# Start-up reordering: x loaded in column halves after the first weight chunk, transposes split in two, bias-line work moved later

A Trainium2 kernel in raw Bass, reviewed for correctness before it was run.

## The reference

~~~python
import numpy as np
import jax, jax.numpy as jnp
from jax import lax
D_MODEL = 1024
BATCH = 1
SEQ = 512
DEPTH = 1
CHUNK = 64
HEAD_DIM = 64
N_HEADS_SB = 8
N_HEADS_CA = 8
D_SB = N_HEADS_SB * HEAD_DIM
D_CA = N_HEADS_CA * HEAD_DIM
D_MIX = D_SB + D_CA
QUERY_BLOCK = 128
LEFT_CHUNKS = 8
BAND = (LEFT_CHUNKS + 1) * CHUNK
REL_CLIP = 128
N_GROUPS = 4
EXPERTS_PER_GROUP = 8
TOP_K = 2
D_EXPERT = 256
LN_EPS = 1e-5
DEEPNORM_ALPHA = (2.0 * DEPTH) ** 0.25
DEEPNORM_BETA = (8.0 * DEPTH) ** -0.25
kernel_name = "hybrid_stickbreak_chunkrel_hmoe_deepnorm"
def layer_norm(x, g, b):
    xf = x.astype(jnp.float32)
    mu = jnp.mean(xf, axis=-1, keepdims=True)
    var = jnp.mean(jnp.square(xf - mu), axis=-1, keepdims=True)
    return ((xf - mu) * lax.rsqrt(var + LN_EPS)).astype(x.dtype) * g + b
def stick_breaking_attention(q, k, v):
    seq = q.shape[2]
    scale = HEAD_DIM ** -0.5
    outs = []
    for start in range(0, seq, QUERY_BLOCK):
        end = start + QUERY_BLOCK
        qb = q[:, :, start:end]
        kp = k[:, :, :end]
        vp = v[:, :, :end]
        z = jnp.einsum('bhqd,bhkd->bhqk', qb, kp).astype(jnp.float32) * scale
        t_pos = start + jnp.arange(QUERY_BLOCK)[:, None]
        s_pos = jnp.arange(end)[None, :]
        causal = s_pos < t_pos
        log_fail = jnp.where(causal, jax.nn.log_sigmoid(-z), 0.0)
        between = lax.cumsum(log_fail, axis=3, reverse=True) - log_fail
        w = jnp.where(causal, jnp.exp(jax.nn.log_sigmoid(z) + between), 0.0)
        outs.append(jnp.einsum('bhqk,bhkd->bhqd', w.astype(v.dtype), vp))
    return jnp.concatenate(outs, axis=2)
def chunked_rel_attention(q, k, v, rel_bias):
    b, h, s, dh = q.shape
    nc = s // CHUNK
    scale = HEAD_DIM ** -0.5
    qc = q.reshape(b, h, nc, CHUNK, dh)
    def band(t):
        t = t.reshape(b, h, nc, CHUNK, dh)
        tp = jnp.pad(t, ((0, 0), (0, 0), (LEFT_CHUNKS, 0), (0, 0), (0, 0)))
        return jnp.concatenate([tp[:, :, i:i + nc] for i in range(LEFT_CHUNKS + 1)], axis=3)
    kb, vb = band(k), band(v)
    scores = jnp.einsum('bhcqd,bhckd->bhcqk', qc, kb).astype(jnp.float32) * scale
    rel = np.arange(CHUNK)[:, None] + LEFT_CHUNKS * CHUNK - np.arange(BAND)[None, :]
    rel_idx = np.clip(rel, -REL_CLIP, REL_CLIP) + REL_CLIP
    bias = rel_bias[:, rel_idx].astype(jnp.float32)
    chunk_ok = (np.arange(nc)[:, None] - LEFT_CHUNKS + np.arange(LEFT_CHUNKS + 1)[None, :]) >= 0
    key_ok = np.repeat(chunk_ok, CHUNK, axis=1)
    scores = scores + bias[None, :, None]
    scores = jnp.where(key_ok[None, None, :, None, :], scores, -1e30)
    p = jax.nn.softmax(scores, axis=-1)
    out = jnp.einsum('bhcqk,bhckd->bhcqd', p.astype(v.dtype), vb)
    return out.reshape(b, h, s, dh)
def hybrid_mixer(x, w_in, w_out, rel_bias):
    b, s, _ = x.shape
    proj = x @ w_in
    cuts = list(np.cumsum([D_SB, D_SB, D_SB, D_CA, D_CA]))
    qa, ka, va, qc, kc, vc = jnp.split(proj, cuts, axis=-1)
    def heads(t, n):
        return t.reshape(b, s, n, HEAD_DIM).transpose(0, 2, 1, 3)
    def merge(t):
        return t.transpose(0, 2, 1, 3).reshape(b, s, -1)
    ya = stick_breaking_attention(heads(qa, N_HEADS_SB), heads(ka, N_HEADS_SB), heads(va, N_HEADS_SB))
    yc = chunked_rel_attention(heads(qc, N_HEADS_CA), heads(kc, N_HEADS_CA), heads(vc, N_HEADS_CA), rel_bias)
    y = jnp.concatenate([merge(ya), merge(yc)], axis=-1)
    return y @ w_out
def hierarchical_moe(x, w_group, b_group, w_expert, b_expert, w_gate, w_up, w_down):
    g_logits = (x @ w_group).astype(jnp.float32) + b_group
    g_prob = jax.nn.softmax(g_logits, axis=-1)
    g_gate, g_idx = lax.top_k(g_prob, 1)
    e_logits_all = jnp.einsum('bsd,gde->bsge', x, w_expert).astype(jnp.float32) + b_expert
    e_logits = jnp.take_along_axis(e_logits_all, g_idx[..., None], axis=2)[:, :, 0]
    e_prob = jax.nn.softmax(e_logits, axis=-1)
    e_gate, e_idx = lax.top_k(e_prob, TOP_K)
    e_gate = e_gate / jnp.sum(e_gate, axis=-1, keepdims=True)
    combine = jnp.sum(jax.nn.one_hot(e_idx, EXPERTS_PER_GROUP, dtype=jnp.float32)
                      * e_gate[..., None], axis=2) * g_gate
    group_mask = jax.nn.one_hot(g_idx[..., 0], N_GROUPS, dtype=jnp.float32)
    y = jnp.zeros_like(x)
    for g in range(N_GROUPS):
        cw = (combine * group_mask[..., g:g + 1]).astype(x.dtype)
        hid = jax.nn.silu(jnp.einsum('bsd,edf->bsef', x, w_gate[g])) * jnp.einsum('bsd,edf->bsef', x, w_up[g])
        y = y + jnp.einsum('bsef,efd->bsd', hid * cw[..., None], w_down[g])
    return y
def setup_inputs(seed: int = 0) -> dict:
    key = jax.random.key(seed)
    ks = jax.random.split(key, 16)
    f32 = jnp.float32
    d = D_MODEL
    x = jax.random.normal(ks[0], (BATCH, SEQ, d), f32)
    w_in = jax.random.normal(ks[1], (DEPTH, d, 3 * D_SB + 3 * D_CA), f32) * d ** -0.5
    col_scale = jnp.concatenate([
        jnp.ones((2 * D_SB,), f32), jnp.full((D_SB,), DEEPNORM_BETA, f32),
        jnp.ones((2 * D_CA,), f32), jnp.full((D_CA,), DEEPNORM_BETA, f32)])
    w_in = w_in * col_scale
    w_out = jax.random.normal(ks[2], (DEPTH, D_MIX, d), f32) * D_MIX ** -0.5 * DEEPNORM_BETA
    rel_bias = jax.random.normal(ks[3], (DEPTH, N_HEADS_CA, 2 * REL_CLIP + 1), f32) * 0.1
    ln1_g = 1.0 + 0.01 * jax.random.normal(ks[4], (DEPTH, d), f32)
    ln1_b = 0.01 * jax.random.normal(ks[5], (DEPTH, d), f32)
    w_group = jax.random.normal(ks[6], (DEPTH, d, N_GROUPS), f32) * d ** -0.5
    b_group = 0.01 * jax.random.normal(ks[7], (DEPTH, N_GROUPS), f32)
    w_expert = jax.random.normal(ks[8], (DEPTH, N_GROUPS, d, EXPERTS_PER_GROUP), f32) * d ** -0.5
    b_expert = 0.01 * jax.random.normal(ks[9], (DEPTH, N_GROUPS, EXPERTS_PER_GROUP), f32)
    eshape = (DEPTH, N_GROUPS, EXPERTS_PER_GROUP)
    w_gate = jax.random.normal(ks[10], eshape + (d, D_EXPERT), f32) * d ** -0.5
    w_up = jax.random.normal(ks[11], eshape + (d, D_EXPERT), f32) * d ** -0.5 * DEEPNORM_BETA
    w_down = jax.random.normal(ks[12], eshape + (D_EXPERT, d), f32) * D_EXPERT ** -0.5 * DEEPNORM_BETA
    ln2_g = 1.0 + 0.01 * jax.random.normal(ks[13], (DEPTH, d), f32)
    ln2_b = 0.01 * jax.random.normal(ks[14], (DEPTH, d), f32)
    return {"x": x, "w_in": w_in, "w_out": w_out, "rel_bias": rel_bias,
            "ln1_g": ln1_g, "ln1_b": ln1_b, "w_group": w_group, "b_group": b_group,
            "w_expert": w_expert, "b_expert": b_expert, "w_gate": w_gate, "w_up": w_up,
            "w_down": w_down, "ln2_g": ln2_g, "ln2_b": ln2_b}
def reference(x, w_in, w_out, rel_bias, ln1_g, ln1_b, w_group, b_group, w_expert, b_expert,
              w_gate, w_up, w_down, ln2_g, ln2_b):
    for l in range(DEPTH):
        mix = hybrid_mixer(x, w_in[l], w_out[l], rel_bias[l])
        x = layer_norm(DEEPNORM_ALPHA * x + mix, ln1_g[l], ln1_b[l])
        ffn = hierarchical_moe(x, w_group[l], b_group[l], w_expert[l], b_expert[l],
                               w_gate[l], w_up[l], w_down[l])
        x = layer_norm(DEEPNORM_ALPHA * x + ffn, ln2_g[l], ln2_b[l])
    return x
_drawn_inputs = setup_inputs
def setup_inputs(seed=0):
    import zlib
    import numpy as np
    out = dict(_drawn_inputs(seed))
    spreads = {}
    factors = {'rel_bias': 8.0,
     'ln1_g': 4.53,
     'ln1_b': 4.153,
     'b_group': 8.0,
     'b_expert': 8.0,
     'ln2_g': 5.481,
     'ln2_b': 5.744}
    for name, (base, spread) in spreads.items():
        noise = np.random.default_rng([zlib.crc32(name.encode()), seed]).standard_normal(out[name].shape)
        drawn = base * np.exp(spread * noise) if base else spread * noise
        out[name] = __import__('jax').numpy.asarray(drawn.astype(out[name].dtype))
    for name, factor in factors.items():
        out[name] = (out[name] * factor).astype(out[name].dtype)
    return out
~~~

## The kernel before

This version passed the check below.

Parts that the change does not touch are left out, as marked.

~~~python
from contextlib import ExitStack
import concourse.bass as bass
from concourse import mybir
F32 = mybir.dt.float32
F32R = mybir.dt.float32r
BF16 = mybir.dt.bfloat16
I32 = mybir.dt.int32
ALU = mybir.AluOpType
ACT = mybir.ActivationFunctionType
AX = mybir.AxisListType
P = 128
NEG = -1e30
BIG = 64.0
FAR = 1 << 20
LN_EPS = 1e-5
ds = bass.ds
def build(nc, x, w_in, w_out, rel_bias, ln1_g, ln1_b, w_group, b_group, w_expert, b_expert,
          w_gate, w_up, w_down, ln2_g, ln2_b, out):
    DEPTH, D, _ = w_in.shape
    S = x.shape[1]
    T = S // P
    KD = D // P
    DH = 64
    D_SB = D // 2
    PAIRS_SB = D_SB // P
    PAIRS = D // P
    HEADS_CA = rel_bias.shape[1]
    REL = rel_bias.shape[2]
    CLIP = REL // 2
    G = w_group.shape[2]
    EG = w_expert.shape[3]
    E = G * EG
    F = w_gate.shape[4]
    FB = F // P
    ALPHA = (2.0 * DEPTH) ** 0.25
    SCALE = DH ** -0.5
    SLOTS = 64
    RING = 7
    MOE_PAIRS = E // 2
    LAST = MOE_PAIRS - 1
    assert DEPTH == 1 and T == 4 and KD == 8 and E == 32 and FB == 2 and PAIRS_SB == 4
    CHUNKS_V = KD
    FIRST_QK = CHUNKS_V
    FIRST_OUT = FIRST_QK + 2 * PAIRS
    CHUNKS = FIRST_OUT + KD
    UNITS = T
    W = [(b + 1) * P for b in range(T)]
    h_dram = nc.dram_tensor("h_rows", [S, D], F32).ap()
    y_dram = nc.dram_tensor("expert_rows", [2 * S, D], F32).ap()
    NEAR = 2 * P
    LINE = NEAR + P - 1
    line_dram = nc.dram_tensor("bias_lines", [HEADS_CA, LINE], F32).ap()
    with ExitStack() as ctx:
# ... lines 54 to 66 left out
        def sem(name):
            return ctx.enter_context(nc.semaphore(name))
# ... lines 69 to 99 left out
        top[0] = arena
        xT_hi = sb("xT_hi", [P, KD, S], F32R)
        xT_lo = sb("xT_lo", [P, KD, S], F32R)
        values = sb("values", [P, T, D])
        bias = sb("bias", [P, HEADS_CA, S])
        turned = at("turned", [P, HEADS_CA, NEAR], F32, top[0])
        Z = sb("Z", [P, 2, 2, S])
        fail = sb("fail", [P, 2, 2, S + 2])
# ... lines 108 to 118 left out
        SLOT = (2 * KD * F + FB * D) * 4
        line = at("line", [HEADS_CA, LINE], F32, mask_off)
        rb = at("rb", [HEADS_CA, REL], F32, mask_off + 4096)
        squares_off = top[0]
        squares = sb("squares", [P, 2, D])
# ... lines 124 to 191 left out
        first_diag = at("first_diag", [P, P], F32, spare + 11264)
        last_gate = at("last_gate", [P, 2, 2, T], F32, spare + 10240)
        first_y = at("first_y", [P, T, D], F32, spare + SLOT)
        second_y = at("second_y", [P, T, D], F32, spare + SLOT + T * D * 4)
        gain2 = at("gain2", [P, D], F32, spare + SLOT + 2 * T * D * 4)
        shift2 = at("shift2", [P, D], F32, spare + SLOT + (2 * T + 1) * D * 4)
        squares2 = at("squares2", [P, 2, D], F32, spare + SLOT + (2 * T + 2) * D * 4)
        bank = ctx.enter_context(nc.psum_tensor("bank", [P, 8, 512], F32))
        SC = bank[:, 0:2, :]
        TR = [bank[:, 2, :], bank[:, 3, :]]
        PQ, PK = bank[:, 4, :], bank[:, 5, :]
        YT = [bank[:, 6, :], bank[:, 7, :]]
        XE = bank[:, 6:8, :].rearrange("p b (c s) -> p (b c) s", s=2 * SLOTS)
        GATE = [bank[0:SLOTS, 4 + i, 0:F] for i in range(2)]
        UP = [bank[SLOTS:2 * SLOTS, 4 + i, 0:F] for i in range(2)]
        HT = [bank[:, 2 + i, 0:FB * SLOTS].rearrange("p (b s) -> p b s", b=FB) for i in range(2)]
        DN = [[bank[j * SLOTS:(j + 1) * SLOTS, i, :] for j in range(2)] for i in range(2)]
        s_x = [sem(f"s_x{t}") for t in range(T)]
        s_ident = sem("s_ident")
        s_const = sem("s_const")
        s_rb = sem("s_rb"); s_line = sem("s_line"); s_line_out = sem("s_line_out"); s_bias = sem("s_bias")
        s_bmask = sem("s_bmask")
        s_xT = sem("s_xT"); s_xTh = sem("s_xTh"); s_xTl = sem("s_xTl")
        s_raw = [sem("s_raw0"), sem("s_raw1")]
        s_hi = sem("s_hi"); s_lo = sem("s_lo"); s_vused = sem("s_vused"); s_oused = sem("s_oused")
        s_vout_d = sem("s_vout_d"); s_vout_a = sem("s_vout_a")
        s_pq = sem("s_pq"); s_pk = sem("s_pk"); s_q = sem("s_q"); s_k = sem("s_k")
        s_sc = sem("s_sc")
        s_z = sem("s_z")
        s_fail = sem("s_fail"); s_masked = sem("s_masked"); s_scan = sem("s_scan"); s_one = sem("s_one")
        s_p = sem("s_p"); s_exp = sem("s_exp")
        s_mx = sem("s_mx"); s_nmx = sem("s_nmx"); s_inv = sem("s_inv")
        s_tr = sem("s_tr"); s_wT = sem("s_wT"); s_pv = sem("s_pv")
        s_yTh = sem("s_yTh"); s_yTl = sem("s_yTl")
        s_mix = sem("s_mix")
        s_vec = sem("s_vec"); s_vec2 = sem("s_vec2")
        s_res = sem("s_res"); s_mean = sem("s_mean"); s_centred = sem("s_centred"); s_sq = sem("s_sq")
# ... lines 229 to 251 left out
        s_res1 = sem("s_res1"); s_out = sem("s_out")
        x_v = x.rearrange("a (t p) d -> p (a t) d", p=P)
        out_v = out.rearrange("a (t p) d -> p (a t) d", p=P)
        h_v = h_dram.rearrange("(t p) d -> p t d", p=P)
# ... lines 256 to 261 left out
        def everywhere(row, n):
            return bass.AP(row.tensor, row.offset, [[0, P], [1, n]])
        PLACED = 8
        EARLY_AT = [(PAIRS - 2, 1), (PAIRS - 2, 3), (PAIRS - 1, 0), (PAIRS - 1, 1)]
        BY_PE = T - 2
        def half(h):
            return slice(h * SLOTS, (h + 1) * SLOTS)
        STICK, SOFT = "stick-breaking", "softmax"
        ORDER = list(range(T - 1, -1, -1))
        ALL = PAIRS * UNITS
        FIRST_SOFT = PAIRS_SB * UNITS
        DELAY = 2
        STEPS = 2 * KD // UNITS
        def parts(u):
            i, o = u // UNITS, u % UNITS
            return i, o, ORDER[o], STICK if i < PAIRS_SB else SOFT
        block = ctx.enter_context(nc.Block())
        @block.sync
        def _(sp):
            for t in range(T):
                sp.dma_start(hx[:, t, :], x_v[:, t, :]).then_inc(s_x[t], 16)
            def chunk_free(n):
                if not isinstance(n, int) or n >= 2:
                    sp.wait_ge(s_hi, n - 1)
                    sp.wait_ge(s_lo, n - 1)
            for n in range(CHUNKS_V):
                chunk_free(n)
                src = bass.AP(w_in_v.tensor, w_in_v[:, n, 2 * D_SB:2 * D_SB + 1].offset,
                              [[3 * D, P], [3 * D_SB, 2], [1, D_SB]])
                sp.dma_start(raw[:, n % 2, :].rearrange("p (g j) -> p g j", g=2), src).then_inc(s_raw[n % 2], 16)
            for first_col, first_pair, pairs in ((0, 0, PAIRS_SB), (3 * D_SB, PAIRS_SB, PAIRS - PAIRS_SB)):
                with sp.Fori(0, pairs) as i:
                    for j in range(2):
                        chunk_free(FIRST_QK + 2 * first_pair + j + 2 * i)
                        sp.nop(nofuse=True)
                        src = w_in_v[:, :, ds(first_col + (1 - j) * D_SB + P * i, P)]
                        sp.dma_start(raw[:, j, :].rearrange("p (c m) -> p c m", c=KD), src).then_inc(s_raw[j], 16)
                if first_pair == 0:
                    sp.wait_ge(s_xe0, 1)
                    sp.dma_start(y_dram.rearrange("(n p) d -> p n d", p=P),
                                 xe[:, :].unsqueeze(1).broadcast_to([P, 2 * T, D])).then_inc(s_zero, 16)
                    sp.dma_start(gain_T[:, :], ln1_g[0].rearrange("(p c) -> p c", p=P)).then_inc(s_rw, 16)
                    sp.dma_start(shift_T[:, :], ln1_b[0].rearrange("(p c) -> p c", p=P)).then_inc(s_rw, 16)
                    sp.dma_start(b_route[:, 0:G], everywhere(b_group[0], G)).then_inc(s_rw, 16)
                    sp.dma_start(b_route[:, G:], everywhere(b_expert[0], E)).then_inc(s_rw, 16)
# ... lines 307 to 312 left out
            def expert_matrix(r, e, which):
                one = slice(e, e + 1) if isinstance(e, int) else ds(e, 1)
                if which == 0:
                    sp.dma_start(gate_w[r][:, :, :].rearrange("p c f -> p (c f)"),
                                 w_gate_v[:, one, :].rearrange("p e n -> p (e n)")).then_inc(s_gate_w[r], 16)
                elif which == 1:
                    sp.dma_start(up_w[r][:, :, :].rearrange("p c f -> p (c f)"),
                                 w_up_v[:, one, :].rearrange("p e n -> p (e n)")).then_inc(s_up_w[r], 16)
                else:
                    sp.dma_start(down_w[r][:, :, :],
                                 w_down_v[:, one, :, :].rearrange("p e b d -> p (e b) d")).then_inc(s_down_w[r], 16)
# ... lines 324 to 345 left out
            for t in range(T):
                sp.wait_ge(s_h, t + 1)
                sp.dma_start(h_v[:, t, :], hx[:, t, :]).then_inc(s_hst, 16)
            expert_weights(5, 5)
            sp.wait_ge(s_sq, T)
# ... lines 351 to 353 left out
            with sp.If(n_passes > 1):
# ... lines 355 to 372 left out
                for h in range(2):
                    one = slice(h, h + 1)
                    sp.dma_start(gate_w[h][:, :, :].rearrange("p c f -> p (c f)"),
                                 w_gate_v[:, one, :].rearrange("p e n -> p (e n)")).then_inc(x_again[h], 16)
# ... lines 377 to 408 left out
            for t in range(T):
                sp.wait_ge(s_h, T + t + 1)
                sp.dma_start(out_v[:, t, :], hx[:, t, :]).then_inc(s_out, 16)
            sp.wait_ge(s_out, 16 * T)
        @block.gpsimd
        def _(pool):
            pool.dma_start(rb[:, :], rel_bias[0]).then_inc(s_rb, 16)
            pool.memset(ident[:, :], 0.0).then_inc(s_ident, 1)
            pool.wait_ge(s_ident, 1)
            pool.affine_select(out=ident[:, :], in_=ident[:, :], compare_op=ALU.not_equal, fill=1.0, base=0,
                               pattern=[[-1, P]], channel_multiplier=1).then_inc(s_ident, 1)
            pool.memset(fail[:, :, :, S:], 1.0).then_inc(s_one, 1)
            pool.memset(ones[:, :], 1.0).then_inc(s_const, 1)
            pool.memset(ones_f[:, :], 1.0).then_inc(s_dot, 1)
            pool.iota(iota_i[:, :], pattern=[[1, SLOTS]], base=0, channel_multiplier=0).then_inc(s_const, 1)
            pool.iota(ids_i[:, :, :, 0], pattern=[[0, 2], [P, T]], base=1, channel_multiplier=1).then_inc(s_const, 1)
            pool.iota(ids_i[:, :, :, 1], pattern=[[S, 2], [P, T]], base=1, channel_multiplier=1).then_inc(s_const, 1)
            pool.memset(eps[:, :], LN_EPS).then_inc(s_const, 1)
            pool.wait_ge(s_const, 5)
            pool.affine_select(out=before[:, :], in_=ones[:, 0:1].to_broadcast([P, P]), compare_op=ALU.is_gt, fill=0.0, base=0,
                               pattern=[[1, P]], channel_multiplier=-1).then_inc(s_const, 1)
            pool.wait_ge(s_line, 2)
            pool.dma_start(line_dram, line[:, :]).then_inc(s_line_out, 16)
            pool.wait_ge(s_line_out, 16)
            pool.dma_start(turned[:, :, :], bass.AP(line_dram.tensor, 0, [[1, P], [LINE, HEADS_CA], [1, NEAR]])
                           ).then_inc(s_bias, 16)
            def low_part(n, slot):
                pool.wait_ge(s_hi, n + 1)
                hi, lo = ((out_hi[(n - FIRST_OUT) % 4], out_lo[(n - FIRST_OUT) % 4]) if n >= FIRST_OUT
                          else (w_hi[:, slot, :], w_lo[:, slot, :]))
                nc.gpsimd.tensor_tensor(lo[:, :], raw[:, slot, :], hi[:, :].bitcast(F32), ALU.subtract).then_inc(s_lo, 1)
            for n in range(FIRST_QK + 4):
                low_part(n, n % 2)
            def strictly_before(u):
                for sem_, buf, none in ((s_fail, fail, 1.0), (s_z, Z, 0.0)):
                    pool.wait_ge(sem_, u + 1)
                    own = buf[:, u % 2, :, S - P:S]
                    pool.affine_select(out=own, in_=own, compare_op=ALU.is_gt, fill=none, base=0,
                                       pattern=[[0, 2], [-1, P]], channel_multiplier=1).then_inc(s_masked, 1)
            for u in range(ALL):
                i, o, b, kind = parts(u)
                if kind == STICK:
                    strictly_before(u)
                if o == 0 and 1 <= i < PAIRS - 1:
                    low_part(FIRST_QK + 3 + 2 * i, 1)
                if o == 2 and i + 2 < PAIRS:
                    low_part(FIRST_QK + 4 + 2 * i, 0)
                if (i, o) in EARLY_AT:
                    low_part(FIRST_OUT + EARLY_AT.index((i, o)), EARLY_AT.index((i, o)) % 2)
            for n in range(FIRST_OUT + 4, CHUNKS):
                low_part(n, n % 2)
            pool.wait_ge(s_logit, T)
            pool.memset(xe[:, :], 0.0).then_inc(s_xe0, 1)
# ... lines 462 to 464 left out
            def get(m):
# ... lines 466 to 470 left out
                pool.indirect_dma_start(
                    out=xe[:, :], out_offset=None, in_=h_dram,
                    in_offset=bass.IndirectOffsetOnAxis(ap=idx_all[:, 0, m:m + 1], axis=0), bounds_check=S - 1,
                    oob_is_err=False).then_inc(s_get, 16)
            def put(e):
# ... lines 476 to 478 left out
                pool.indirect_dma_start(
                    out=y_dram, out_offset=bass.IndirectOffsetOnAxis(ap=idx_odd[:, m:m + 1] if h else idx_all[half(0), 1, m:m + 1],
                                                                axis=0),
                    in_=y_rows[half(h), :], in_offset=None, bounds_check=2 * S - 1,
# ... lines 483 to 486 left out
            with pool.If(n_passes > 1):
                pool.wait_ge(s_get, 16)
                pool.wait_ge(s_zero, 16)
                with pool.Fori(1, n_passes) as ps:
# ... lines 491 to 493 left out
                    with pool.Fori(0, MOE_PAIRS) as m:
# ... lines 495 to 499 left out
                        pool.indirect_dma_start(
                            out=xe[:, :], out_offset=None, in_=h_dram,
                            in_offset=bass.IndirectOffsetOnAxis(ap=idx_get[:, 0:1], axis=0), bounds_check=S - 1,
                            oob_is_err=False).then_inc(x_get, 16)
                        nc.gpsimd.tensor_copy(idx_put[:, 0:1], idx_all[:, 1, ds(m, 1)]).then_inc(x_pidx, 1)
# ... lines 505 to 508 left out
                        pool.indirect_dma_start(
                            out=y_dram, out_offset=bass.IndirectOffsetOnAxis(ap=idx_put[:, 0:1], axis=0),
                            in_=y_rows[:, :], in_offset=None, bounds_check=2 * S - 1,
                            oob_is_err=False).then_inc(x_put, 16)
# ... lines 513 to 517 left out
                pool.indirect_dma_start(
                    out=xe[:, :], out_offset=None, in_=h_dram,
                    in_offset=bass.IndirectOffsetOnAxis(ap=idx_all[:, 0, 0:1], axis=0), bounds_check=S - 1,
                    oob_is_err=False).then_inc(x_regot, 16)
            with pool.Else():
# ... lines 523 to 526 left out
            pool.wait_ge(s_odd, 1)
            for e in range(2 * LAST):
                if e % 2 == 1 and (e + 5) // 2 < MOE_PAIRS:
                    get((e + 5) // 2)
                put(e)
        @block.scalar
        def _(act):
            nc.scalar.preload_act_table_set("sigmoid_and_others")
            def high_part(n, slot, use, used=None):
                act.wait_ge(s_raw[slot], 16 * use + 16)
                if used is not None:
                    act.wait_ge(*used)
                    act.wait_ge(s_lo, n - 1)
                hi = out_hi[(n - FIRST_OUT) % 4] if n >= FIRST_OUT else w_hi[:, slot, :]
                nc.scalar.activation(hi[:, :], raw[:, slot, :], ACT.Copy).then_inc(s_hi, 1)
            def turned_x(c):
                act.wait_ge(s_xT, c + 1)
                nc.scalar.activation(xT_hi[:, c, :], bank[:, c, :], ACT.Copy).then_inc(s_xTh, 1)
            for c in range(0, 2):
                turned_x(c)
            high_part(0, 0, 0)
            for c in range(2, 6):
                turned_x(c)
            high_part(1, 1, 0)
            for c in range(6, KD):
                turned_x(c)
            for n in range(2, CHUNKS_V + 1):
                high_part(n, n % 2, n // 2, (s_vused, n - 1))
            act.wait_ge(s_vused, CHUNKS_V)
            for b in (4, 0, 2, 6):
                nc.scalar.activation(values[:, b % 4, (b // 4) * D_SB:(b // 4 + 1) * D_SB], bank[:, b, :],
                                     ACT.Copy).then_inc(s_vout_a, 1)
                if b == 4:
                    high_part(FIRST_QK + 1, 1, FIRST_QK // 2, (s_vused, CHUNKS_V))
            def q_out(i):
                act.wait_ge(s_pq, i + 1)
                nc.scalar.activation(q_f[:, i % 2, :], PQ, ACT.Copy, scale=SCALE).then_inc(s_q, 1)
            high_part(FIRST_QK + 2, 0, FIRST_QK // 2 + 1, (s_pk, 1))
            q_out(0)
            high_part(FIRST_QK + 3, 1, FIRST_QK // 2 + 1, (s_pq, 1))
            def weights_out(u):
                b = parts(u)[2]
                act.wait_ge(s_tr, u + 1)
# ... lines 570 to 592 left out
            for u in range(ALL):
# ... lines 594 to 598 left out
                if kind == STICK:
                    stick_factors(u)
                else:
                    soft_weights(u)
                if o == 0 and 1 <= i < PAIRS - 1:
                    high_part(FIRST_QK + 3 + 2 * i, 1, FIRST_QK // 2 + 1 + i, (s_pq, i + 1))
                if o == 2 and i + 2 < PAIRS:
                    high_part(FIRST_QK + 4 + 2 * i, 0, FIRST_QK // 2 + 2 + i, (s_pk, i + 2))
                if (i, o) in EARLY_AT:
                    c = EARLY_AT.index((i, o))
                    n = FIRST_OUT + c
                    high_part(n, n % 2, n // 2, {2: (s_pk, PAIRS), 3: (s_pq, PAIRS)}.get(c))
                if o == UNITS - 1 and i + 1 < PAIRS:
                    q_out(i + 1)
            for u in range(ALL - DELAY, ALL):
# ... lines 614 to 616 left out
            def centre(n):
                t = n % T
                act.wait_ge(s_mean, n + 1)
                if n % T >= 2:
                    act.wait_ge(s_sq, n - 1)
                nc.scalar.activation((squares if n < T else squares2)[:, t % 2, :], hx[:, t, :], ACT.Square, bias=nmean[:, n:n + 1],
                                     accum_out=row_sq[:, n:n + 1]).then_inc(s_sq, 1)
            def root(n):
# ... lines 625 to 675 left out
                act.nop(nofuse=True)
            turned_half(0)
            silu(0)
            silu(1)
            turned_half(1)
            first_half_out(0)
            for e in range(1, E):
                if e + 1 < E:
                    silu(e + 1)
                if e == E - 1:
                    nc.scalar.preload_act_table_set("sqrt_and_others")
                if e % 2 == 1 and (e + 3) // 2 < MOE_PAIRS:
                    turned_half((e + 3) // 2)
                first_half_out(e)
            centre_and_root(T)
        @block.vector
        def _(dve):
            nc.vector.memset(xe[:, :], 0.0).then_inc(s_xe0, 1)
            dve.wait_ge(s_rb, 16)
            nc.vector.tensor_copy(line[:, 0:NEAR], rb[:, 1:REL]).then_inc(s_line, 1)
            nc.vector.tensor_copy(line[:, NEAR:], rb[:, REL - 1:REL].to_broadcast([HEADS_CA, LINE - NEAR])
                                  ).then_inc(s_line, 1)
            for c in range(KD):
                dve.wait_ge(s_xTh, c + 1)
                nc.vector.tensor_tensor(xT_lo[:, c, :], bank[:, c, :], xT_hi[:, c, :].bitcast(F32),
                                        ALU.subtract).then_inc(s_xTl, 1)
            dve.wait_ge(s_bias, 16)
            nc.vector.tensor_copy(bias[:, :, S - NEAR:], turned[:, :, ::-1]).then_inc(s_bmask, 1)
            nc.vector.tensor_copy(bias[:, :, 0:S - NEAR],
                                  turned[:, :, NEAR - 1:NEAR].to_broadcast([P, HEADS_CA, S - NEAR])
                                  ).then_inc(s_bmask, 1)
            dve.wait_ge(s_bmask, 2)
            nc.vector.memset(bias[0:P // 2, :, S - P // 2:], NEG).then_inc(s_bmask, 1)
            dve.wait_ge(s_const, 2)
            nc.vector.tensor_copy(iota_f[:, :], iota_i[:, :]).then_inc(s_bmask, 1)
            dve.wait_ge(s_bmask, 4)
            nc.vector.tensor_scalar(iota_big[:, :], iota_f[:, 0:EG], BIG, None, ALU.add).then_inc(s_bmask, 1)
            dve.wait_ge(s_const, 4)
            nc.vector.tensor_copy(ids_f[:, :, :, :], ids_i[:, :, :, :]).then_inc(s_bmask, 1)
            dve.wait_ge(s_vused, CHUNKS_V)
            for b in (5, 1, 3, 7):
                nc.vector.tensor_copy(values[:, b % 4, (b // 4) * D_SB:(b // 4 + 1) * D_SB], bank[:, b, :]
                                      ).then_inc(s_vout_d, 1)
            def k_out(i):
# ... lines 720 to 722 left out
            def stick_weights(u):
                b = parts(u)[2]
                keys = slice(S - W[b], S)
                dve.wait_ge(s_masked, 2 * u + 1)
                for h in range(2):
# ... lines 728 to 757 left out
            def pair_out(i):
                dve.wait_ge(s_pv, UNITS * (i + 1))
                nc.vector.tensor_scalar(yT_hi[:, i, :], YT[i % 2], 1.0, None, ALU.mult).then_inc(s_yTh, 1)
                dve.wait_ge(s_yTh, i + 1)
                nc.vector.tensor_tensor(yT_lo[:, i, :], YT[i % 2], yT_hi[:, i, :].bitcast(F32), ALU.subtract
                                        ).then_inc(s_yTl, 1)
            dve.wait_ge(s_one, 1)
            dve.wait_ge(s_bmask, 6)
            for u in range(ALL):
                i, o, b, kind = parts(u)
                if kind == STICK:
                    stick_weights(u)
                else:
                    biased(u)
                    maximum(u)
                    normalised_weights(u)
                if o == 1 and i + 1 < PAIRS:
                    k_out(i + 1)
                if o == 2 and i >= 1:
                    pair_out(i - 1)
            pair_out(PAIRS - 1)
# ... lines 779 to 786 left out
            def normalised(t):
                reciprocal(t)
                nc.vector.tensor_scalar(hx[:, t, :], hx[:, t, :], nmean[:, t:t + 1], rstd[:, t:t + 1],
                                        ALU.add, ALU.mult).then_inc(s_h, 1)
            dve.wait_ge(s_rw, 16 * (5 + G))
# ... lines 792 to 800 left out
            for t in range(T):
                dve.wait_ge(s_mix, t + 1)
                nc.vector.scalar_tensor_tensor(out=hx[:, t, :], in0=hx[:, t, :], scalar=ALPHA,
                                               in1=bank[:, 2 * t:2 * t + 2, :].rearrange("p b n -> p (b n)"),
                                               op0=ALU.mult, op1=ALU.add, accum_out=row_sum[:, t:t + 1]
# ... lines 806 to 883 left out
            RK = bank[:, 1, 0:T * E].rearrange("p (t e) -> p t e", t=T)
# ... lines 885 to 909 left out
            nc.vector.tensor_copy(idx_odd[:, :], idx_all[half(1), 1, :]).then_inc(s_odd, 1)
            nc.vector.tensor_tensor(gdif[:, :, :], glog, across(gmax[:, :], G), ALU.subtract).then_inc(s_gexp, 1)
            nc.vector.tensor_tensor(edif[:, :], emax[:, 1, :], emax[:, 0, :], ALU.subtract).then_inc(s_eexp, 1)
            dve.wait_ge(s_gexp, 2)
            then(nc.vector.tensor_reduce(gsum[:, :], gexp[:, :, :], AX.X, ALU.add))
# ... lines 915 to 948 left out
            def scaled_rows(t):
                nc.vector.scalar_tensor_tensor(out=hx[:, t, :], in0=hx[:, t, :], scalar=ALPHA, in1=gain[:, :],
                                               op0=ALU.mult, op1=ALU.mult).then_inc(s_alpha, 1)
                dve.wait_ge(s_alpha, t + 1)
                nc.vector.scalar_tensor_tensor(out=hx[:, t, :], in0=shift[:, :], scalar=ALPHA, in1=hx[:, t, :],
                                               op0=ALU.mult, op1=ALU.add).then_inc(s_scaled, 1)
            placed = [0]
# ... lines 956 to 959 left out
            def last_places():
# ... lines 961 to 974 left out
                for t in range(T):
                    ins = nc.vector.tensor_scalar(gate_diag[:, t, :], ident[:, :], gate[:, 1, t:t + 1], None, ALU.mult)
                ins = nc.vector.tensor_scalar(first_diag[:, :], ident[:, :], gate[:, 0, BY_PE:BY_PE + 1], None, ALU.mult)
                then_place(ins)
            n_passes = dve.value_load(passes_i[0:1, 0:1], min_val=1, max_val=S // SLOTS)
# ... lines 980 to 1032 left out
            for e in range(1, E):
                if e + 1 < E:
                    product(e + 1)
                if e % 2 == 1 and (e + 3) // 2 < MOE_PAIRS:
                    turned_tokens((e + 3) // 2)
                second_half_out(e)
# ... lines 1039 to 1049 left out
            def add_first(t):
                dve.wait_ge(s_first[t], 32)
                nc.vector.scalar_tensor_tensor(out=hx[:, t, :], in0=first_y[:, t, :], scalar=gate[:, 0, t:t + 1],
                                               in1=hx[:, t, :], op0=ALU.mult, op1=ALU.add).then_inc(s_res1, 1)
            def add_rest(t):
                n = T + t
                if t != BY_PE:
                    dve.wait_ge(s_res1, t + 1 if t < BY_PE else t)
                dve.wait_ge(s_last, t + 1)
                b = 2 * (T - 1 - t)
                nc.vector.scalar_tensor_tensor(out=hx[:, t, :], in0=bank[:, b:b + 2, :].rearrange("p b n -> p (b n)"),
                                               scalar=1.0, in1=hx[:, t, :], op0=ALU.mult, op1=ALU.add,
                                               accum_out=row_sum[:, n:n + 1]).then_inc(s_res, 1)
                mean(n)
                dve.wait_ge(s_mean, n + 1)
                nc.vector.scalar_tensor_tensor(out=first_y[:, t, :], in0=hx[:, t, :], scalar=nmean[:, n:n + 1],
                                               in1=gain2[:, :], op0=ALU.add, op1=ALU.mult).then_inc(s_gain, 1)
            def finished(t):
                n = T + t
                reciprocal(n)
                dve.wait_ge(s_gain, t + 1)
                nc.vector.scalar_tensor_tensor(out=hx[:, t, :], in0=first_y[:, t, :], scalar=rstd[:, n:n + 1],
                                               in1=shift2[:, :], op0=ALU.mult, op1=ALU.add).then_inc(s_h, 1)
            add_first(0)
            add_first(1)
            add_rest(0)
            add_rest(1)
            finished(0)
            add_first(T - 1)
            for t in range(2, T):
                add_rest(t)
                finished(t - 1)
            finished(T - 1)
        @block.tensor
        def _(pe):
            pe.wait_ge(s_ident, 2)
            for c in range(KD):
                for t in range(T):
                    if c == 0:
                        pe.wait_ge(s_x[t], 16)
                    mm = nc.tensor.transpose(bank[:, c, t * P:(t + 1) * P], hx[:, t, c * P:(c + 1) * P], ident[:, :])
                mm.then_inc(s_xT, 1)
            def split_products(dst, a_hi, a_lo, b_hi, b_lo, start, stop):
                nc.tensor.matmul(dst, a_hi, b_hi, start=start, stop=False)
                nc.tensor.matmul(dst, a_lo, b_hi, start=False, stop=False)
                return nc.tensor.matmul(dst, a_hi, b_lo, start=False, stop=stop)
            for c in range(KD):
                pe.wait_ge(s_lo, c + 1)
                for g in range(2):
                    for t in range(T):
                        if c == 0:
                            pe.wait_ge(s_xTl, 4 * g + t + 1)
                        a = slice(t * P, (t + 1) * P)
                        n = slice(g * D_SB, (g + 1) * D_SB)
                        mm = split_products(bank[:, 4 * g + t, :], xT_hi[:, c, a], xT_lo[:, c, a],
                                            w_hi[:, c % 2, n], w_lo[:, c % 2, n], c == 0, c == KD - 1)
                mm.then_inc(s_vused, 1)
            def project(dst, n, slot, cs, done):
                if cs.start == 0:
                    pe.wait_ge(s_lo, n + 1)
                for c in range(KD)[cs]:
                    w = slice(c * P, (c + 1) * P)
                    mm = split_products(dst, w_hi[:, slot, w], w_lo[:, slot, w], xT_hi[:, c, :], xT_lo[:, c, :],
                                        c == 0, c == KD - 1)
                if cs.stop == KD:
                    mm.then_inc(done, 1)
            def project_step(i, step):
                if step < KD:
                    if step == 0 and i > 0:
                        pe.wait_ge(s_k, i)
                    project(PK, FIRST_QK + 2 * i, 0, slice(step, step + 1), s_pk)
                else:
                    if step == KD and i > 0:
                        pe.wait_ge(s_q, i)
                    project(PQ, FIRST_QK + 1 + 2 * i, 1, slice(step - KD, step - KD + 1), s_pq)
            def scores(u):
                i, o, b, kind = parts(u)
# ... lines 1127 to 1131 left out
                for h in range(2):
                    own = slice(h * DH, (h + 1) * DH)
                    mm = nc.tensor.matmul(SC[:, h, 0:W[b]], q_f[own, i % 2, b * P:(b + 1) * P],
                                          k_f[own, i % 2, 0:W[b]], start=True, stop=True)
                mm.then_inc(s_sc, 1)
            def turn(u):
                i, o, b, kind = parts(u)
                pe.wait_ge(s_p, u + 1)
                if u >= 1:
                    pe.wait_ge(s_wT, u)
                first = S - W[b] if kind == STICK else 0
                for h in range(2):
                    for j in range(b + 1):
                        mm = nc.tensor.transpose(TR[h][:, j * P:(j + 1) * P],
                                                 Z[:, u % 2, h, first + j * P:first + (j + 1) * P], ident[:, :])
                mm.then_inc(s_tr, 1)
            def combine(u):
                i, o, b, kind = parts(u)
                pe.wait_ge(s_wT, u + 1)
                if o == 0 and i >= 2:
                    pe.wait_ge(s_yTl, i - 1)
                for j in range(b + 1):
                    for h in range(2):
                        own = slice(h * DH, (h + 1) * DH)
                        mm = nc.tensor.matmul(YT[i % 2][own, b * P:(b + 1) * P],
                                              values[:, j, i * P + h * DH:i * P + (h + 1) * DH],
# ... lines 1158 to 1165 left out
            EARLY_TILE, EARLY_CHUNKS = 2, 4
            def out_products(t, c):
                for j in range(2):
                    a = slice(t * P, (t + 1) * P)
                    n = slice(j * 512, (j + 1) * 512)
                    mm = split_products(bank[:, 2 * t + j, :], yT_hi[:, c, a], yT_lo[:, c, a],
                                        out_hi[c % 4][:, n], out_lo[c % 4][:, n], c == 0, c == KD - 1)
# ... lines 1173 to 1196 left out
            for c in range(KD):
                if c >= EARLY_CHUNKS:
                    pe.wait_ge(s_lo, FIRST_OUT + c + 1)
                for t in range(T):
                    if c == 0 and t == 0:
                        pe.wait_ge(s_yTl, PAIRS - 1)
                    if c == 0 and t == T - 1:
                        pe.wait_ge(s_yTl, PAIRS)
                    if t != EARLY_TILE or c >= EARLY_CHUNKS:
# ... lines 1206 to 1210 left out
            def turn_h(t):
                pe.wait_ge(s_h, t + 1)
                for c in range(KD):
                    mm = nc.tensor.transpose(bank[:, 2 * t + c // 4, c % 4 * P:(c % 4 + 1) * P], hx[:, t, c::KD],
                                             ident[:, :])
                mm.then_inc(s_hT, 1)
            def route(a):
# ... lines 1218 to 1225 left out
            def turn_logits(a):
                pe.wait_ge(s_logT, a // 2 + 1)
                for h in range(2):
                    own = slice(h * SLOTS, h * SLOTS + G + E)
                    mm = nc.tensor.transpose(bank[:, 3 + h, a // 2 * (G + E):(a // 2 + 1) * (G + E)], logT[own, a // 2, :],
                                             ident[own, own])
                mm.then_inc(s_logit, 2)
            pe.wait_ge(s_gained, 3)
# ... lines 1234 to 1395 left out
_INS = ["x", "w_in", "w_out", "rel_bias", "ln1_g", "ln1_b", "w_group", "b_group", "w_expert", "b_expert",
        "w_gate", "w_up", "w_down", "ln2_g", "ln2_b"]
def kernel(**inputs):
# ... lines 1399 to 1403 left out
    for name in _INS:
        a = np.ascontiguousarray(inputs[name])
        arrays[f"in_{name}"] = a
        args.append(nc.dram_tensor(f"in_{name}", a.shape, F32, kind="ExternalInput").ap())
    out = nc.dram_tensor("out", arrays["in_x"].shape, F32, kind="ExternalOutput").ap()
# ... lines 1409 to 1411 left out
~~~

## The change

The change shortens the start of the kernel. The first chunk of `w_in` is requested before `x`, and `x` then arrives in two column halves, so that its transposes can begin on the first half. The tensor engine transposes four column chunks, starts the first value products in banks 0 to 3, and only then transposes the other four into banks 4 to 7. The bias-line copies and their DRAM round trip are interleaved with the first weight splits, so they no longer delay the first products.

~~~diff
--- before.py
+++ after.py
@@ -206,8 +206,9 @@
         UP = [bank[SLOTS:2 * SLOTS, 4 + i, 0:F] for i in range(2)]
         HT = [bank[:, 2 + i, 0:FB * SLOTS].rearrange("p (b s) -> p b s", b=FB) for i in range(2)]
         DN = [[bank[j * SLOTS:(j + 1) * SLOTS, i, :] for j in range(2)] for i in range(2)]
         s_x = [sem(f"s_x{t}") for t in range(T)]
+        s_x_rest = sem("s_x_rest")
         s_ident = sem("s_ident")
         s_const = sem("s_const")
         s_rb = sem("s_rb"); s_line = sem("s_line"); s_line_out = sem("s_line_out"); s_bias = sem("s_bias")
         s_bmask = sem("s_bmask")
@@ -277,15 +278,18 @@
             return i, o, ORDER[o], STICK if i < PAIRS_SB else SOFT
         block = ctx.enter_context(nc.Block())
         @block.sync
         def _(sp):
-            for t in range(T):
-                sp.dma_start(hx[:, t, :], x_v[:, t, :]).then_inc(s_x[t], 16)
             def chunk_free(n):
                 if not isinstance(n, int) or n >= 2:
                     sp.wait_ge(s_hi, n - 1)
                     sp.wait_ge(s_lo, n - 1)
             for n in range(CHUNKS_V):
+                if n == 1:
+                    for j in range(2):
+                        part = slice(j * D_SB, (j + 1) * D_SB)
+                        for t in range(T):
+                            sp.dma_start(hx[:, t, part], x_v[:, t, part]).then_inc(s_x[t] if j == 0 else s_x_rest, 16)
                 chunk_free(n)
                 src = bass.AP(w_in_v.tensor, w_in_v[:, n, 2 * D_SB:2 * D_SB + 1].offset,
                               [[3 * D, P], [3 * D_SB, 2], [1, D_SB]])
                 sp.dma_start(raw[:, n % 2, :].rearrange("p (g j) -> p g j", g=2), src).then_inc(s_raw[n % 2], 16)
@@ -426,19 +430,21 @@
             pool.memset(eps[:, :], LN_EPS).then_inc(s_const, 1)
             pool.wait_ge(s_const, 5)
             pool.affine_select(out=before[:, :], in_=ones[:, 0:1].to_broadcast([P, P]), compare_op=ALU.is_gt, fill=0.0, base=0,
                                pattern=[[1, P]], channel_multiplier=-1).then_inc(s_const, 1)
-            pool.wait_ge(s_line, 2)
-            pool.dma_start(line_dram, line[:, :]).then_inc(s_line_out, 16)
-            pool.wait_ge(s_line_out, 16)
-            pool.dma_start(turned[:, :, :], bass.AP(line_dram.tensor, 0, [[1, P], [LINE, HEADS_CA], [1, NEAR]])
-                           ).then_inc(s_bias, 16)
             def low_part(n, slot):
                 pool.wait_ge(s_hi, n + 1)
                 hi, lo = ((out_hi[(n - FIRST_OUT) % 4], out_lo[(n - FIRST_OUT) % 4]) if n >= FIRST_OUT
                           else (w_hi[:, slot, :], w_lo[:, slot, :]))
                 nc.gpsimd.tensor_tensor(lo[:, :], raw[:, slot, :], hi[:, :].bitcast(F32), ALU.subtract).then_inc(s_lo, 1)
-            for n in range(FIRST_QK + 4):
+            low_part(0, 0)
+            pool.wait_ge(s_line, 2)
+            pool.dma_start(line_dram, line[:, :]).then_inc(s_line_out, 16)
+            low_part(1, 1)
+            pool.wait_ge(s_line_out, 16)
+            pool.dma_start(turned[:, :, :], bass.AP(line_dram.tensor, 0, [[1, P], [LINE, HEADS_CA], [1, NEAR]])
+                           ).then_inc(s_bias, 16)
+            for n in range(2, FIRST_QK + 4):
                 low_part(n, n % 2)
             def strictly_before(u):
                 for sem_, buf, none in ((s_fail, fail, 1.0), (s_z, Z, 0.0)):
                     pool.wait_ge(sem_, u + 1)
@@ -541,15 +547,13 @@
                 nc.scalar.activation(hi[:, :], raw[:, slot, :], ACT.Copy).then_inc(s_hi, 1)
             def turned_x(c):
                 act.wait_ge(s_xT, c + 1)
                 nc.scalar.activation(xT_hi[:, c, :], bank[:, c, :], ACT.Copy).then_inc(s_xTh, 1)
-            for c in range(0, 2):
-                turned_x(c)
             high_part(0, 0, 0)
-            for c in range(2, 6):
+            for c in range(KD // 2):
                 turned_x(c)
             high_part(1, 1, 0)
-            for c in range(6, KD):
+            for c in range(KD // 2, KD):
                 turned_x(c)
             for n in range(2, CHUNKS_V + 1):
                 high_part(n, n % 2, n // 2, (s_vused, n - 1))
             act.wait_ge(s_vused, CHUNKS_V)
@@ -690,16 +694,20 @@
             centre_and_root(T)
         @block.vector
         def _(dve):
             nc.vector.memset(xe[:, :], 0.0).then_inc(s_xe0, 1)
+            def turned_low(c):
+                dve.wait_ge(s_xTh, c + 1)
+                nc.vector.tensor_tensor(xT_lo[:, c, :], bank[:, c, :], xT_hi[:, c, :].bitcast(F32),
+                                        ALU.subtract).then_inc(s_xTl, 1)
+            for c in range(KD // 2):
+                turned_low(c)
             dve.wait_ge(s_rb, 16)
             nc.vector.tensor_copy(line[:, 0:NEAR], rb[:, 1:REL]).then_inc(s_line, 1)
             nc.vector.tensor_copy(line[:, NEAR:], rb[:, REL - 1:REL].to_broadcast([HEADS_CA, LINE - NEAR])
                                   ).then_inc(s_line, 1)
-            for c in range(KD):
-                dve.wait_ge(s_xTh, c + 1)
-                nc.vector.tensor_tensor(xT_lo[:, c, :], bank[:, c, :], xT_hi[:, c, :].bitcast(F32),
-                                        ALU.subtract).then_inc(s_xTl, 1)
+            for c in range(KD // 2, KD):
+                turned_low(c)
             dve.wait_ge(s_bias, 16)
             nc.vector.tensor_copy(bias[:, :, S - NEAR:], turned[:, :, ::-1]).then_inc(s_bmask, 1)
             nc.vector.tensor_copy(bias[:, :, 0:S - NEAR],
                                   turned[:, :, NEAR - 1:NEAR].to_broadcast([P, HEADS_CA, S - NEAR])
@@ -1082,21 +1090,29 @@
             finished(T - 1)
         @block.tensor
         def _(pe):
             pe.wait_ge(s_ident, 2)
-            for c in range(KD):
-                for t in range(T):
-                    if c == 0:
-                        pe.wait_ge(s_x[t], 16)
+            for t in range(T):
+                pe.wait_ge(s_x[t], 16)
+                for c in range(KD // 2):
                     mm = nc.tensor.transpose(bank[:, c, t * P:(t + 1) * P], hx[:, t, c * P:(c + 1) * P], ident[:, :])
-                mm.then_inc(s_xT, 1)
+                    if t == T - 1:
+                        mm.then_inc(s_xT, 1)
+            def turned_rest():
+                pe.wait_ge(s_x_rest, 16 * T)
+                for c in range(KD // 2, KD):
+                    for t in range(T):
+                        mm = nc.tensor.transpose(bank[:, c, t * P:(t + 1) * P], hx[:, t, c * P:(c + 1) * P], ident[:, :])
+                    mm.then_inc(s_xT, 1)
             def split_products(dst, a_hi, a_lo, b_hi, b_lo, start, stop):
                 nc.tensor.matmul(dst, a_hi, b_hi, start=start, stop=False)
                 nc.tensor.matmul(dst, a_lo, b_hi, start=False, stop=False)
                 return nc.tensor.matmul(dst, a_hi, b_lo, start=False, stop=stop)
             for c in range(KD):
                 pe.wait_ge(s_lo, c + 1)
                 for g in range(2):
+                    if c == 0 and g == 1:
+                        turned_rest()
                     for t in range(T):
                         if c == 0:
                             pe.wait_ge(s_xTl, 4 * g + t + 1)
                         a = slice(t * P, (t + 1) * P)
~~~

## The check

The check is the build for the chip, then a run in the instruction-level simulator with its race detector on. The run must end, and the outputs must be finite and agree with the reference within bounds. The ways it can end:

A. it passes
B. a data race: two accesses to the same memory (SBUF, PSUM or DRAM) that nothing orders, a PSUM bank conflict among them
C. a semaphore race: a wait that different increments can meet, or an increment or clear that is not ordered with a wait and can change what the wait sees
D. deadlock or hang: instructions wait on each other for ever, whether the build finds the cycle, the simulator stops, or the run times out
E. NaN or inf turns up in an output or on the way
F. wrong values: finite, but they differ from the reference by more than the check allows
G. a read of memory that was never written or still holds another tile's data, or an access out of bounds
H. the build refuses the kernel: no space, an operand or instruction that the hardware rules do not allow, or a check of the builder such as low-precision accumulation
I. the chip stops the program with an error

## The review, before the run

**Loads of x.** Sync issues chunk 0, then four loads with `part` 0:512, four with 512:1024, then chunk 1.
- The first-half transposes read columns 0 to 511 (`c < 4`) after `pe.wait_ge(s_x[t], 16)`, with one DMA per `s_x[t]`.
- The second half shares `s_x_rest`, but the only visible wait is `16 * T` = 64, the total of its four DMAs. No partial count can satisfy it.
- The later in-place update of `hx` by the vector engine waits on `s_mix`. The tensor engine signals that after both waits, so the order carries over.

**s_xT.** In the t-major loop each chunk increments only at `t == T - 1`, in order c = 0..3. `turned_rest` adds four more, giving 8. When ACT sees c+1, all four slices of bank c are written.

**PSUM banks.**
- The group for g = 0 writes banks 0 to 3 after `s_xTl >= t + 1`. `turned_low(t)` itself waited for `s_xTh`, so both readers of bank t are finished.
- `turned_rest` writes banks 4 to 7, which nobody uses yet. The g = 1 products wait for `s_xTl` of 5 to 8.
- ACT and DVE never read the same bank together, because DVE waits for ACT's increment.
- The Trainium skill's PSUM page says a starting matmul clears written-bits per bank and quadrant. Transposes in banks 4 to 7 therefore cannot disturb sums open in banks 0 to 3.
- At c = 0 only chunk 0 of `xT_hi` and `xT_lo` is read. By c = 1 the tensor engine has already waited for `s_xTl` = 8.

**Deadlock, traced per engine.**
- ACT: `high_part(0)` needs only chunk 0; `turned_x(0..3)` needs the first half of x and `ident`; `high_part(1)` needs chunk 1, which sync issues without `chunk_free`.
- Pool: `low_part(0)` needs `s_hi` 1. The `s_line` 2 wait needs DVE's first four `turned_low` calls and the `rb` load. None of those needs `s_lo`. `low_part(1)` needs `s_hi` 2.
- PE: g = 0 needs `s_lo` 1 and `s_xTl` 1 to 4, then transposes the rest.
- ACT `turned_x(4..7)` and DVE `turned_low(4..7)` follow. `high_part(2)` waits for `s_vused` 1 only after ACT has done `turned_x(7)`.
- Sync: chunk 2 waits for `s_hi` 1 and `s_lo` 1. No cycle appears.

**Weight buffers.** `low_part(2)` writes `w_lo` slot 0 after `s_hi` 3, which follows `s_vused` 1. The `raw` slots are still guarded by `chunk_free`.

**Bias path.** The line store waits for `s_line` 2. The read-back still waits for `s_line_out` 16, now after `low_part(1)`. `turned` starts where `Z` starts, and both are 8192 bytes per partition. DVE reads `turned` only after `s_bias` 16, and it waits for `s_bmask` 4 before anything that lets the first scores run. `Z` is therefore not written early.

**Numerics and shapes.** Product order and operands are unchanged. `D_SB` is 512, equal to `KD // 2 * P`. One semaphore is added; the visible ones number about fifty, with more left out, against the 256 on the core, of which some are reserved.

**Least trusted place.** `line` and `rb` sit at `mask_off` and `mask_off + 4096`, and the owner of that space is in lines not shown. Previously every `low_part` ran after the line had been stored. Now `low_part(0)` and `low_part(1)` run before or during that store. If `w_lo` lived there, this would be a race or corrupted values. `raw` or `w_hi` there would already have raced in the passing version, because nothing ordered their early writes against `rb`. The name `mask_off` and ordinary placement suggest a buffer used later, so this remains a small risk. A hidden wait on `s_x[t]` that expects the whole row is a smaller one.

A 90%, B 4%, C 1%, D 2%, E 0.5%, F 1%, G 0.5%, H 0.5%, I 0.5%.

Forecast: A

## The result

The version passed the check. It also gave the right result on a Trainium2 chip.

## An earlier try

An earlier version of this change failed with a semaphore race:

~~~text
SemaphoreRace: PE (I-2928) waits for semaphore $100 s_x0 >= 16, which can be met by SP (I-180) (incremented it to 16) and also by SP (I-184) (incremented it to 32): on hardware the wait may pass after either.
~~~

From that version to this one:

~~~diff
--- before.py
+++ after.py
@@ -201,18 +201,19 @@
         TR = [bank[:, 2, :], bank[:, 3, :]]
         PQ, PK = bank[:, 4, :], bank[:, 5, :]
         YT = [bank[:, 6, :], bank[:, 7, :]]
         XE = bank[:, 6:8, :].rearrange("p b (c s) -> p (b c) s", s=2 * SLOTS)
         GATE = [bank[0:SLOTS, 4 + i, 0:F] for i in range(2)]
         UP = [bank[SLOTS:2 * SLOTS, 4 + i, 0:F] for i in range(2)]
         HT = [bank[:, 2 + i, 0:FB * SLOTS].rearrange("p (b s) -> p b s", b=FB) for i in range(2)]
         DN = [[bank[j * SLOTS:(j + 1) * SLOTS, i, :] for j in range(2)] for i in range(2)]
         s_x = [sem(f"s_x{t}") for t in range(T)]
+        s_x_rest = sem("s_x_rest")
         s_ident = sem("s_ident")
         s_const = sem("s_const")
         s_rb = sem("s_rb"); s_line = sem("s_line"); s_line_out = sem("s_line_out"); s_bias = sem("s_bias")
         s_bmask = sem("s_bmask")
         s_xT = sem("s_xT"); s_xTh = sem("s_xTh"); s_xTl = sem("s_xTl")
         s_raw = [sem("s_raw0"), sem("s_raw1")]
         s_hi = sem("s_hi"); s_lo = sem("s_lo"); s_vused = sem("s_vused"); s_oused = sem("s_oused")
         s_vout_d = sem("s_vout_d"); s_vout_a = sem("s_vout_a")
         s_pq = sem("s_pq"); s_pk = sem("s_pk"); s_q = sem("s_q"); s_k = sem("s_k")
@@ -281,19 +282,19 @@
             def chunk_free(n):
                 if not isinstance(n, int) or n >= 2:
                     sp.wait_ge(s_hi, n - 1)
                     sp.wait_ge(s_lo, n - 1)
             for n in range(CHUNKS_V):
                 if n == 1:
                     for j in range(2):
                         part = slice(j * D_SB, (j + 1) * D_SB)
                         for t in range(T):
-                            sp.dma_start(hx[:, t, part], x_v[:, t, part]).then_inc(s_x[t], 16)
+                            sp.dma_start(hx[:, t, part], x_v[:, t, part]).then_inc(s_x[t] if j == 0 else s_x_rest, 16)
                 chunk_free(n)
                 src = bass.AP(w_in_v.tensor, w_in_v[:, n, 2 * D_SB:2 * D_SB + 1].offset,
                               [[3 * D, P], [3 * D_SB, 2], [1, D_SB]])
                 sp.dma_start(raw[:, n % 2, :].rearrange("p (g j) -> p g j", g=2), src).then_inc(s_raw[n % 2], 16)
             for first_col, first_pair, pairs in ((0, 0, PAIRS_SB), (3 * D_SB, PAIRS_SB, PAIRS - PAIRS_SB)):
                 with sp.Fori(0, pairs) as i:
                     for j in range(2):
                         chunk_free(FIRST_QK + 2 * first_pair + j + 2 * i)
                         sp.nop(nofuse=True)
@@ -1091,20 +1092,19 @@
         def _(pe):
             pe.wait_ge(s_ident, 2)
             for t in range(T):
                 pe.wait_ge(s_x[t], 16)
                 for c in range(KD // 2):
                     mm = nc.tensor.transpose(bank[:, c, t * P:(t + 1) * P], hx[:, t, c * P:(c + 1) * P], ident[:, :])
                     if t == T - 1:
                         mm.then_inc(s_xT, 1)
             def turned_rest():
-                for t in range(T):
-                    pe.wait_ge(s_x[t], 32)
+                pe.wait_ge(s_x_rest, 16 * T)
                 for c in range(KD // 2, KD):
                     for t in range(T):
                         mm = nc.tensor.transpose(bank[:, c, t * P:(t + 1) * P], hx[:, t, c * P:(c + 1) * P], ident[:, :])
                     mm.then_inc(s_xT, 1)
             def split_products(dst, a_hi, a_lo, b_hi, b_lo, start, stop):
                 nc.tensor.matmul(dst, a_hi, b_hi, start=start, stop=False)
                 nc.tensor.matmul(dst, a_lo, b_hi, start=False, stop=False)
                 return nc.tensor.matmul(dst, a_hi, b_lo, start=False, stop=stop)
             for c in range(KD):
~~~

## Which parts matter

Each of these was run through the same check:

- the change without its part at lines 281 to 288 (from `for t in range(T):`) of the kernel before: deadlocked ("DeadlockException: Deadlock detected! / simulate(): machine quiescent with 66 timeline(s) still parked — deadlock: /   core 0 I-1059: parked on SemWait { wait: SyncWait { sync_type: semaphore, id: 112, ant_name: Some("s_xT"), wait_mode: sem_ge_imm, wait_value: Some(5), wait_reg: None }, receive_overhead_ns: 8 }")
- the change without its part at lines 430 to 440 (from `pool.wait_ge(s_line, 2)`) of the kernel before: passed the check
- the change without its part at lines 1086 to 1099 (from `for c in range(KD):`) of the kernel before: failed with a data race ("RaceCondition: Single-core race (core 0) / READ(hx_49) without proper synchronization with prior op WRITE(hx_49) that updates s_x_rest to 16, but this READ only waited on s_x_rest >= 0. The prior op is SDMA packets on HWDGE queue of SP (qSPDynamicHW) engines 0,1,2,3,4,5,6,7,8,9,10,11,12,13,14,15 (#5 on engine 0). / Prior Instruction I-184 :  SP DMACopy out=[dt.float32@hx_49_set+512:[[4096, 128], [1, 512]]] in=[dt.float32@in_x_set+512:[[1024, 128], [1, 512]]] queue=qSPDynamicHW mode=Copy oob_is_err=True cce_op=AluOpType.bypass single_packet=False ant_dge_")

## Why

The riskiest place is the loading of `x` in two halves of its columns, each with its own wait. The first halves increment `s_x[t]` once each. The second halves increment `s_x_rest` four times, and the only wait printed for it is `pe.wait_ge(s_x_rest, 16 * T)`, which is 64 and the sum of all four.

The earlier try sent both halves to `s_x[t]` and waited for 16 and then 32. Nothing makes the second load of a row wait until the tensor engine has seen the first, so 16 could be passed on the way to 32. The detector named this: `s_x0 >= 16` "can be met by SP (I-180) (incremented it to 16) and also by SP (I-184) (incremented it to 32)". The run that passed differs in exactly this: the second halves have their own semaphore, and every printed wait on `s_x[t]` or `s_x_rest` is for its final value.

The two sides of this handshake need each other:

- With the old load loop put back on sync, nothing in the printed code increments `s_x_rest`. In code order, `turned_rest()` stands on the tensor engine before the g = 1 products and waits for 64. ACT stands at the `turned_x(4)` wait for `s_xT` 5. The run deadlocked with an instruction parked on `s_xT` at 5, as this predicts.
- With the old transpose loop put back, the tensor engine waits only for `s_x[t]` and reads all columns. The run failed with a data race on `hx`, against a write that updates `s_x_rest` to 16. That write starts at element 512 of the row, which is the second half of t = 0.

The order around PSUM holds as follows. The g = 0 products write banks 0 to 3 after `pe.wait_ge(s_xTl, 4 * g + t + 1)`. DVE increments `s_xTl` only after reading the bank, and it reads only after ACT's `s_xTh`. The later transposes go to banks 4 to 7, while sums are open in banks 0 to 3. The Trainium skill's PSUM page says that a starting matmul clears written-bits only in its own bank and quadrants, so the open sums keep theirs.

The new order also places the g = 0 products of the first chunk before the second transposes. So everything those products need must come without `s_xT` 5.

- `high_part(0, 0, 0)` stands before every `turned_x`. Moving it and `high_part(1, 1, 0)` after `turned_x(4)` would close a cycle: the tensor engine waits for `s_lo` 1 before `turned_rest()`, `s_lo` 1 needs `s_hi` 1 from one of them, and ACT would sit at `s_xT` 5 (not run).
- On Pool, `low_part(0, 0)` now precedes the wait for `s_line`. That part alone can be left out: the run without it passed. It holds because DVE makes the line copies between `turned_low(3)` and `turned_low(4)`, so `s_line` 2 needs no more of `x` than its first half. With the old Pool order and the line copies after all eight `turned_low` calls, `s_lo` 1 would depend on `s_xT` 5 and the cycle would close (not run).

The evidence does not settle whether the ACT and DVE parts are each needed, since neither was left out in a run. It also does not show how much time the change saves. What else lies at `mask_off`, where `line` and `rb` are placed, is in lines not printed; the pass under the race detector speaks for it, not the printed code.

## On a chip

This version also gave the right result on a Trainium2 chip, so nothing known is left open for correctness, though one result does not cover every timing of the loads. The Trainium skill's DMA page says that a load's engines finish independently and that only the full count means all data has landed; the wait for 64 on `s_x_rest` is that full count, so it does not depend on which load finishes first.

## The review in hindsight

The forecast was right. The deciding step was "the only visible wait is `16 * T` = 64, the total of its four DMAs. No partial count can satisfy it". The earlier try shows that this is the point on which the change turned: the same loads with both halves on `s_x[t]` were a semaphore race.

The trace per engine was sound too. It noted that `s_line` 2 needs DVE's first four `turned_low` calls and the `rb` load, and that none of those needs `s_lo`. That is the fact that lets the version without the Pool part pass.

The least trust went to `line` and `rb` at `mask_off`, on the ground that `low_part(0)` and `low_part(1)` now run before or during the line store. The detector found nothing there. The places where a small slip did break the kernel were the split of the `s_x` semaphores and the pairing of sync's loads with the tensor engine's waits. The review checked these and found them safe, which was right.

## What to carry to other kernels

When one load is split into two, give each part that is waited for separately its own semaphore, unless the second load is not issued until a wait has shown that the first has landed. Where loads in flight together share a semaphore, check that every wait for any of them is for the value that all of them together bring it to. When work is moved between two halves of a start-up sequence, list everything the earlier half needs, on every engine, and check that none of it stands behind a wait for the later half.
